# A change to a kernel

A Trainium2 kernel in Tile. Each change is traced through the code before it is run; then its result is given, and at the end why.

## The inputs

From the reference program:

~~~python
D_MODEL = 1024
BATCH = 1
SEQ = 512
DEPTH = 2
HEAD_DIM = 64
D_FF = 2816
ROPE_THETA = 10000.0
NORM_EPS = 1e-6
NEG_INF = -1e30
A_HEADS = 4
A_VDIM = 2 * HEAD_DIM
A_OUT = A_HEADS * A_VDIM
A_QBLOCK = 128
A_SIZES = (2 * A_HEADS * HEAD_DIM, 2 * A_HEADS * HEAD_DIM, A_OUT)
A_COLS = sum(A_SIZES)
B_HEADS = 8
B_DIM = B_HEADS * HEAD_DIM
B_W_RANK = 64
B_A_RANK = 64
B_G_RANK = 128
B_GN_EPS = 64e-5
B_SIZES = (B_DIM, B_DIM, B_DIM, B_W_RANK, B_A_RANK, B_G_RANK)
B_COLS = sum(B_SIZES)
AB_COLS = A_COLS + B_COLS
C_HEADS = 8
C_KV_GROUPS = 2
C_HPG = C_HEADS // C_KV_GROUPS
C_OUT = C_HEADS * HEAD_DIM
C_KVW = C_KV_GROUPS * HEAD_DIM
CMP_BLOCK = 32
CMP_STRIDE = 16
CMP_HIDDEN = 256
SLC_BLOCK = 64
N_SELECT = 16
WINDOW = 512
C_QBLOCK = 64
FORCE_BONUS = 1e4
C_SIZES = (C_OUT, C_KVW, C_KVW, C_KVW, C_KVW, C_KVW, C_KVW, 3 * C_HEADS)
C_COLS = sum(C_SIZES)
D_HEADS = 4
D_QK = 64
D_V = 128
D_OUT = D_HEADS * D_V
D_CHUNK = 64
D_CONV = 4
D_COLS = sum(D_SIZES)
~~~

The reference program's inputs, by name, type and shape:

~~~text
x: float32 [1, 512, 1024]
ffa_norm: float32 [2, 1024]
ffa_gate: float32 [2, 1024, 2816]
ffa_up: float32 [2, 1024, 2816]
ffa_down: float32 [2, 2816, 1024]
mix_norm: float32 [2, 1024]
ffb_norm: float32 [2, 1024]
ffb_gate: float32 [2, 1024, 2816]
ffb_up: float32 [2, 1024, 2816]
ffb_down: float32 [2, 2816, 1024]
ab_w_in: float32 [1, 1024, 3328]
ab_w_out: float32 [1, 1024, 1024]
diff_lam: float32 [1, 4, 64]
diff_subln: float32 [1, 128]
rwkv_mu: float32 [1, 1792]
rwkv_w0: float32 [1, 512]
rwkv_w2: float32 [1, 64, 512]
rwkv_a0: float32 [1, 512]
rwkv_a2: float32 [1, 64, 512]
rwkv_g2: float32 [1, 128, 512]
rwkv_kk: float32 [1, 512]
rwkv_ka: float32 [1, 512]
rwkv_rk: float32 [1, 8, 64]
rwkv_lnw: float32 [1, 512]
rwkv_lnb: float32 [1, 512]
cd_w_in: float32 [1, 1024, 2848]
cd_w_out: float32 [1, 1024, 1024]
nsa_pe_k: float32 [1, 32, 64]
nsa_w1_k: float32 [1, 2048, 256]
nsa_w2_k: float32 [1, 256, 64]
nsa_pe_v: float32 [1, 32, 64]
nsa_w1_v: float32 [1, 2048, 256]
nsa_w2_v: float32 [1, 256, 64]
mlstm_conv_w: float32 [1, 4, 512]
mlstm_conv_b: float32 [1, 512]
mlstm_ig_b: float32 [1, 4]
mlstm_fg_b: float32 [1, 4]
mlstm_norm: float32 [1, 512]
final_norm: float32 [1024]
~~~

## The kernel

This version passes the check below. Parts that the changes do not touch are left out, as marked.

~~~python
import math
from contextlib import ExitStack, contextmanager, nullcontext
import numpy as np
import concourse.bass as bass
import concourse.tile as tile
from concourse import mybir
F32 = mybir.dt.float32
FR = mybir.dt.float32r
BF = mybir.dt.bfloat16
AF = mybir.ActivationFunctionType
ALU = mybir.AluOpType
AX = mybir.AxisListType
P = 128
T = 512
NT = T // P
D = 1024
KD = D // P
DFF = 2816
NF = DFF // P
HF = NF // 2
EPS = 1e-6
NEG = -1e30
LC = 64
NCH = T // LC
EH = math.exp(-0.5)
N_CMP = 31
LEVELS = (2, 4, 8, 16)
def _rope(pos):
    inv = (10000.0 ** (-np.arange(0, 64, 2, dtype=np.float32) / 64)).astype(np.float32)
    ang = np.asarray(pos, np.float32)[:, None] * inv[None, :]
    ang = np.concatenate([ang, ang], axis=-1).astype(np.float32)
    sgn = np.concatenate([-np.ones(32, np.float32), np.ones(32, np.float32)])
    cos, sin = np.cos(ang).T, np.sin(ang).T
    return np.tile(cos, (2, 1)), np.tile(sin, (2, 1)), np.tile(sin * sgn[:, None], (2, 1))
def _pack(parts):
    cols, at = [], {}
    n = 0
    for name, a in parts:
        a = np.asarray(a, np.float32).reshape(P, -1)
        at[name] = (n, a.shape[1])
        n += a.shape[1]
        cols.append(a)
    return np.ascontiguousarray(np.concatenate(cols, axis=1)), at
def _constants():
# ... lines 45 to 47 left out
    main = [
        ("ident", np.eye(P)),
        ("ones", np.ones((P, P))),
        ("causal", np.where(c128[None, :] <= p[:, None], 0.0, NEG)),
# ... lines 52 to 55 left out
    rwkv = [
# ... lines 57 to 61 left out
        ("reset", np.tile((np.arange(T) % LC != 0), (P, 1))),
    ]
    end = 16 * np.arange(N_CMP) + 31
    ccos, csin, _ = _rope(end)
    tok = np.arange(NT)[None, :, None] * P + p[:, None, None]
    valid = np.zeros((P, NT, 32), bool)
    valid[:, :, :N_CMP] = end[None, None, :] <= tok
    nsa = [
        ("ccos", np.concatenate([ccos, np.zeros((P, 1))], axis=1)),
        ("csin", np.concatenate([csin, np.zeros((P, 1))], axis=1)),
        ("cadd", np.where(valid, 0.0, NEG)),
        ("cmul", valid),
    ]
    return {"main": _pack(main), "rope": _pack(rope), "rwkv": _pack(rwkv), "nsa": _pack(nsa)}
CONST = _constants()
HALF = (slice(0, 64), slice(64, 128))
LAM0 = 0.8 - 0.6 * math.exp(-0.3 * 0)
H64 = lambda ap: ap.rearrange("p (c t) -> p c t", t=LC)
BUFS = {
    "": {"raw": 3, "wsp": 3, "tmp": 3},
    "ffn": {"xi": NT, "xn": 2, "fr": 2, "g": 2, "u": 2, "hhi": HF, "hlo": HF, "sum": 2, "shi": 2, "slo": 2},
    "m0": {"rkv": 4, "wag": 2, "tr": 4, "pc": 2, "AR": 2, "Sr0": 2, "Sr1": 2, "X": 3, "Y": 2, "w1": 2, "S": 7, "Sq": 2,
           "bonus": 1, "dq": 1, "dk": 1, "sm_m": 4, "sm_e": 2, "smT": 1, "z": 4, "ss": 2, "junk": 1},
    "m1": {"mqk": 4, "og": 4, "pair": 2, "mz": 3, "nqs": 2, "nk": 2, "nkl": 2, "nv": 2, "ce": 2, "cst": 2, "nz": 3, "ethi": 2,
           "etlo": 2, "sm_m": 2, "sm_e": 5, "mvt": 1, "hid": 3, "junk": 2},
}
BANKS = {"mm": 2, "s": 2, "t": 2, "ov": 1, "ms": 1}
TURNS = ("mm", "s", "t", "ov", "mm", "s", "t", "ms")
STREAMS0 = {"mm": "mm", "pi": "s", "s": "t", "pc": "ov", "py": "ms", "aux": "ms"}
STREAMS1 = {"aux": "ms", **{n: n for n in BANKS}}
AHEAD = {"inv": 200, "chain": 700}
AHEAD1 = {"k": 20, "comp": 100, "head": 50}
ORDER0 = [("in", 0), ("prep", 0), ("in", 1), ("inv", 0), ("din", 0), ("in", 2), ("chain", 0), ("inv", 1), ("attn", 0),
          ("chain", 1), ("in", 3), ("inv", 2), ("chain", 2), ("din", 1), ("out", 0), ("attn", 1), ("din", 2), ("attn", 2),
          ("din", 3), ("inv", 3), ("attn", 3), ("out", 1), ("out", 2), ("chain", 3), ("out", 3)]
ORDER1 = [("v", 0), ("kvc", 0), ("kvc", 1), ("k", 0), ("q", 0), ("q", 1), ("comp", 0), ("gates", 0), ("v", 1), ("q", 2),
          ("q", 3), ("og", 0), ("k", 1), ("nsa", 3), ("qk", 0), ("qk", 1), ("qk", 2), ("nsa", 2), ("og", 1), ("og", 2),
          ("qk", 3), ("og", 3), ("act", 0), ("val", 0), ("head", 0), ("nsa", 1), ("val", 1), ("head", 1), ("nsa", 0), ("val", 2),
          ("head", 2), ("val", 3), ("head", 3), ("outc", 0), ("outm", 0)]
OUT_LAST = ORDER1[-1][0]
PLAN = (("SSSSW", "WWWWWW", "WWWWW", "WWWWWW"), ("SSSWW", "WWWWWW", "WWWWW", "WWWWWW"))
SCALE_DVE = ((1, 1), (3, 1))
class Trunk:
    def __init__(self, ctx, tc, a):
        self.tc, self.nc, self.a = tc, tc.nc, a
        nc = self.nc
        pool = lambda name, bufs, **kw: ctx.enter_context(tc.tile_pool(name=name, bufs=bufs, **kw))
# ... lines 109 to 111 left out
        self.raw = pool("raw", BUFS[""]["raw"])
        self.wsp = pool("wsp", BUFS[""]["wsp"])
        self.tmp = pool("tmp", BUFS[""]["tmp"])
        self.ps = pool("ps", 1, space=bass.MemoryType.PSUM)
# ... lines 116 to 120 left out
        arr, at = CONST["main"]
        main = self.cp.tile([P, arr.shape[1]], F32, name="c_main")
        self.main = lambda name: main[:, at[name][0]:at[name][0] + P]
        self.ident, self.ones, self.causal_t = self.main("ident"), self.main("ones"), self.main("causal_t")
        self.load_main = lambda c0, c1: nc.sync.dma_start(main[:, c0:c1], a["c_main"][:, c0:c1])
        self.eps = self.cp.tile([P, 1], F32, name="eps")
        nc.vector.memset(self.eps, EPS)
        self.identb = self.cp.tile([P, P], BF, name="identb")
        self.causal = self.cp.tile([P, 2 * P], BF, name="causal")
    @contextmanager
    def phase(self, name, streams):
        with self.tc.tile_pool(name=name, bufs=1, reuse_waits="tile") as pool:
            self.pool, self.streams, self.turn, self.bufs = pool, streams, 0, BUFS[name]
            yield pool
    def psum(self, stream="mm"):
        if isinstance(self.streams, dict):
            tag = self.streams[stream]
        elif stream == "aux":
            tag = TURNS[-1]
        else:
            tag = self.streams[self.turn % len(self.streams)]
            self.turn += 1
        return self.ps.tile([P, T], F32, name="ps", tag="ps_" + tag, bufs=BANKS[tag])
    def temp(self):
        return self.tmp.tile([P, T], F32, name="t", tag="t")
    def tile(self, name, shape=(P, T), dt=F32):
        return self.pool.tile(list(shape), dt, name=name, bufs=self.bufs.get(name, 1))
    def behind(self, ins, before):
        for b in before:
            self.tc.add_manual_dep(ins.ins, b.ins.name, mybir.DependencyInfo(
                mybir.DependencyClass.NoSync, mybir.DependencyReason.DATA), reason="table")
        return ins
    def act(self, *args, **kw):
        ins = self.nc.scalar.activation(*args, **kw)
        if self.table is not None:
            self.behind(ins, [self.table])
        self.looked_up.append(ins)
    def use_table(self, name):
        load = self.nc.scalar.preload_act_table_set(name)
        self.table = self.behind(load, self.looked_up)
        self.looked_up = []
    def log_exp_table(self):
        self.use_table("natural_log_exp_and_others")
    def load_const(self, pool, name):
        arr, at = CONST[name]
        t = pool.tile([P, arr.shape[1]], F32, name=f"c_{name}")
        self.nc.sync.dma_start(t, self.a[f"c_{name}"])
        return {k: t[:, o:o + n] for k, (o, n) in at.items()}, at
    def load_vectors(self, rows, dma):
        nc = self.nc
        total = sum(n for _, _, n in rows)
        vr = self.tile("vr", (total, P))
# ... lines 173 to 178 left out
        vecs = self.cp.tile([P, total], F32, name="vecs_" + rows[0][0])
# ... lines 180 to 203 left out
    def vec(self, name, i):
        return self.vecs[name][:, i:i + 1]
    def mm3(self, out, w, x, start, stop):
        mm = self.nc.tensor.matmul
        mm(out, w[0], x[0], start=start, stop=False)
        mm(out, w[0], x[1], start=False, stop=False)
        mm(out, w[1], x[0], start=False, stop=stop)
    def weights(self, srcs, shape, raws=None):
# ... lines 212 to 214 left out
        raw = self.raw.tile([P, D], F32, name="wraw")
# ... lines 216 to 223 left out
    def split_weights(self, raw, shape):
        nc = self.nc
        view = lambda t: t[:, :shape[0] * shape[1]].rearrange("p (k c) -> p k c", k=shape[0])
        hi = self.wsp.tile([P, D], FR, name="whi")
        lo = self.wsp.tile([P, D], FR, name="wlo")
        if len(raw.shape) == 3:
            h, l = view(hi), view(lo)
        else:
            h, l = hi[:, :raw.shape[1]], lo[:, :raw.shape[1]]
        nc.scalar.activation(h, raw, AF.Copy)
        nc.vector.tensor_sub(l, raw, h.bitcast(F32))
        return view(hi), view(lo)
    def column_weights(self, w, *cols):
        if len(cols) == 1 and isinstance(cols[0], int):
            cols = ((0, cols[0], P),)
        return self.weights([(o, w[:, c:c + n].rearrange("(k p) c -> p k c", p=P)) for o, c, n in cols], (KD, P))
    def split_x(self, src, k, scale=None):
        nc = self.nc
        hi = self.xwp.tile([P, T], FR, name="xhi", tag="xhi")
        lo = self.xwp.tile([P, T], FR, name="xlo", tag="xlo")
        if scale is None:
            nc.scalar.activation(hi, src, AF.Copy)
            nc.vector.tensor_sub(lo, src, hi.bitcast(F32))
        else:
            nc.scalar.activation(hi, src, AF.Copy, scale=scale)
            nc.vector.scalar_tensor_tensor(lo, src, scale, hi.bitcast(F32), op0=ALU.mult, op1=ALU.subtract)
        return hi, lo
    def set_x(self, k, xt, norm=None):
        nc = self.nc
        self.x[k], self.norm_next = xt, norm is not None
        self.norm_in = norm
        if norm is not None:
            self.xw[k] = self.split_x(xt, k, norm(k))
        self.add_square(k)
        if k == KD - 1 and norm is not None:
            self.set_rstd(self.norm_place)
    def add_square(self, k):
        nc = self.nc
        sq = self.temp()
        nc.scalar.activation(sq, self.x[k], AF.Square)
        if k == 0:
            self.acc = sq
        else:
            (nc.gpsimd if self.norm_next and self.rstd is not None else nc.vector).tensor_add(self.acc, self.acc, sq)
    def set_rstd(self, place=-70):
        nc = self.nc
        p = self.psum("aux")
        with self.tc.high_priority(place):
            nc.tensor.matmul(p, self.ones, self.acc, start=True, stop=True)
        s = self.temp()
        self.log_exp_table()
        self.act(s, p, AF.Ln, bias=self.eps, scale=1.0 / D)
        self.rstd = self.cp.tile([P, T], F32, name="rstd")
        self.act(self.rstd, s, AF.Exp, scale=-0.5)
    def load_x(self, norm, first=()):
        nc, a = self.nc, self.a
        self.load_main(0, P)
        xs = [self.tile("xi", (P, 2, D))[:, 0] for t in range(NT)]
# ... lines 282 to 285 left out
        ps = [self.psum("mm" if k < KD - 1 else "aux") for k in range(KD)]
# ... lines 287 to 289 left out
        def keep(k):
            self.x[k] = self.xp.tile([P, T], F32, name="x")
            if k % 2:
                nc.vector.tensor_copy(self.x[k], ps[k])
            else:
                nc.scalar.activation(self.x[k], ps[k], AF.Copy)
# ... lines 296 to 303 left out
    def after_load(self):
        nc = self.nc
        self.load_main(P, 4 * P)
        for k in range(KD):
            self.add_square(k)
        self.set_rstd()
        nc.vector.tensor_copy(self.identb, self.ident)
        nc.vector.memset(self.causal[:, :P], 0.0)
        nc.vector.tensor_copy(self.causal[:, P:], self.main("causal"))
        self.late_vectors()
# ... lines 314 to 337 left out
    def hidden8(self, wg, wu, ft, norm, plan):
        nc = self.nc
        ws = [self.ready.pop(0) if self.ready else self.column_weights(w, ft * P) for w in (wg, wu)]
# ... lines 341 to 350 left out
        g = self.tile("g")
        nc.vector.tensor_mul(g, pg, self.rstd)
        self.act(g, g, AF.Silu)
        u = self.tile("u")
# ... lines 355 to 357 left out
    def down_weights(self, wd, dp, hs):
        parts = [hs[i:i + 3] for i in range(0, len(hs), 3)]
        return [(*self.weights([(0, wd[part[0][0] * P:(part[-1][0] + 1) * P, dp * P:dp * P + 256].rearrange(
            "(k p) c -> p k c", p=P))], (len(part), 256)), [h for _, h in part]) for part in parts]
    def down_products(self, out, j, part, cols, first, last):
        hi, lo, hs = part
        for i, h in enumerate(hs):
            self.mm3(out, (hi[:, i, j * P:j * P + P], lo[:, i, j * P:j * P + P]), [t[:, cols] for t in h],
                     first and i == 0, last and i == len(hs) - 1)
    def down(self, wd, dp, hs):
        pd = [self.psum(), self.psum()]
        parts = self.down_weights(wd, dp, hs)
        for part in parts:
            for j, p in enumerate(pd):
                self.down_products(p, j, part, slice(0, T), part is parts[0], part is parts[-1])
        for j, p in enumerate(pd):
            x = self.x[dp + j]
            self.nc.vector.scalar_tensor_tensor(x, p, 0.5, x, op0=ALU.mult, op1=ALU.add)
    def split_hidden(self, u):
        hi, lo = self.tile("hhi", dt=FR), self.tile("hlo", dt=FR)
        self.nc.scalar.activation(hi, u, AF.Copy)
        self.nc.vector.tensor_sub(lo, u, hi.bitcast(F32))
        return hi, lo
    def column_forms(self, norm):
        nc = self.nc
        forms = []
        for k in range(0, KD, 2):
# ... lines 385 to 388 left out
            both = self.tile("xi", (P, 2, D)).rearrange("p a (f t) -> p a f t", f=4)
            hi, lo = both[:, 0].bitcast(FR), both[:, 1].bitcast(FR)
            t = self.tile("sum", (P, D)).rearrange("p (f t) -> p f t", f=4)
# ... lines 392 to 399 left out
    def hidden7(self, wg, wu, ft):
# ... lines 401 to 405 left out
        ru = self.raw.tile([P, D], F32, name="wraw").rearrange("p (k c) -> p k c", k=KD)
# ... lines 407 to 409 left out
        def sums(first, second):
            t = self.tile("sum", (P, D)).rearrange("p (f k c) -> p f k c", f=2, k=4)
            nc.vector.tensor_add(t[:, 0], *first)
            nc.vector.tensor_add(t[:, 1], *(second if len(second) == 2 else (t[:, 0], *second)))
            return t
        def split(t):
            hi, lo = [self.tile(n, (P, D), FR).rearrange("p (f k c) -> p f k c", f=2, k=4) for n in ("shi", "slo")]
            nc.scalar.activation(hi, t, AF.Copy)
            nc.vector.tensor_sub(lo, t, hi.bitcast(F32))
            return [(hi[:, j], lo[:, j]) for j in range(2)]
# ... lines 420 to 428 left out
        def products(out, w, x, first):
            for j in range(4):
                for i, (a, b) in enumerate(((w[0], x[j][0]), (w[0], x[j][1]), (w[1], x[j][0]))):
                    nc.tensor.matmul(out, a[:, j], b, start=first and i + j == 0, stop=i + j == 5, skip_group_check=True)
        gt, ut = self.tile("g"), self.tile("u")
# ... lines 434 to 471 left out
    def project(self, *cols):
        w = self.column_weights(self.w_in, *cols)
        p = self.psum("mm")
        for k in range(KD):
            self.mm3(p, (w[0][:, k], w[1][:, k]), self.xw[k], k == 0, k == KD - 1)
        return p
    def scaled(self, name, *cols, scale=None):
        p = self.project(*cols)
        t = self.tile(name) if name else self.temp()
        if scale is None:
            self.nc.vector.tensor_mul(t, p, self.rstd)
        else:
            self.nc.vector.scalar_tensor_tensor(t, p, scale, self.rstd, op0=ALU.mult, op1=ALU.mult)
        return t
    def out_project(self, w, rows, outs, last, norm, ring=None):
        nc = self.nc
        os_, ws = [], []
        if ring:
            ohi, olo = [self.tile(ring, (P, 2, T), FR).rearrange("p a t -> p (a t)") for _ in range(2)]
        else:
            ohi = self.wsp.tile([P, D], FR, name="whi")
            olo = self.wsp.tile([P, D], FR, name="wlo")
# ... lines 494 to 501 left out
        for d in range(KD):
# ... lines 503 to 507 left out
            if last:
                self.set_x(d, x, norm)
    def out_project4(self, w, r0, rows, outs, parts, last, norm):
        nc = self.nc
        os_ = list(zip(*[sum(t, []) for t in parts]))
# ... lines 513 to 527 left out
    def rope(self, t, out):
        nc = self.nc
        sw = self.temp()
        for b in range(4):
            nc.sync.dma_start(sw[b * 32:b * 32 + 32, :], t[(b ^ 1) * 32:(b ^ 1) * 32 + 32, :])
        nc.vector.tensor_mul(sw, sw, self.trig["sin"])
        nc.vector.tensor_mul(out, t, self.trig["cos"])
        nc.vector.tensor_add(out, out, sw)
        return out
    def to_tokens(self, t, out, stream, rows=P):
        nc = self.nc
        p = self.psum(stream)
        for i in range(NT):
            nc.tensor.transpose(p[:, i * rows:(i + 1) * rows], t[:rows, i * P:(i + 1) * P], self.ident[:rows, :rows])
        nc.scalar.activation(out, p[:, :NT * rows].rearrange("p (a b) -> p a b", b=rows), AF.Copy)
        return out
    def to_columns(self, toks, stream):
        p = self.psum(stream)
        for i, t in enumerate(toks):
            self.nc.tensor.transpose(p[:, i * P:(i + 1) * P], t, self.ident)
        return p
    def softmax_rows(self, score, G, i, z):
# ... lines 550 to 560 left out
        m = self.tile("sm_m", (P, 4))
        nc.vector.tensor_reduce(m[:, :G], s[:, :G * n].rearrange("p (h t) -> p h t", t=n), AX.X, ALU.max, negate=True)
        e = self.tile("sm_e")
# ... lines 564 to 566 left out
    def transpose_rows(self, e, n, stream):
        nc = self.nc
        p = self.psum(stream)
        for j in range(n):
            nc.tensor.transpose(p[:, j * P:(j + 1) * P], e[:, j * P:(j + 1) * P], self.ident)
        t = self.tile("smT", (P, NT, P))
        nc.vector.tensor_copy(t[:, :n, :].rearrange("p a b -> p (a b)"), p[:, :n * P])
        return t
    def mix0(self, norm):
        a = self.a
        self.w_in, w_out = a["ab_w_in"][0], a["ab_w_out"][0]
        with self.phase("m0", STREAMS0):
# ... lines 579 to 582 left out
            self.dkl = [self.tile("dkl", (P, 2, T), FR)]
# ... lines 584 to 609 left out
    def shifted(self, c0, row, name):
        nc = self.nc
        p = self.project(c0)
        pr = self.tile("pr", (P, T + 1))
        nc.vector.memset(pr[:, 0:1], 0.0)
        nc.vector.tensor_mul(pr[:, 1:], p, self.rstd)
        t = self.temp()
        nc.scalar.activation(t, pr[:, :T], AF.Copy, scale=self.vec("mu", row))
        out = self.tile(name)
        nc.vector.scalar_tensor_tensor(out, pr[:, 1:], self.mu1[:, row:row + 1], t, op0=ALU.mult, op1=ALU.add)
        return out
    def rwkv_low(self):
        nc = self.nc
        self.mu1 = self.tile("mu1", (P, 14))
        nc.vector.tensor_scalar(self.mu1, self.vecs["mu"], -1.0, 1.0, op0=ALU.mult, op1=ALU.add)
        self.gneps = self.tile("gneps", (P, 2))
        nc.vector.memset(self.gneps[:, 0:1], 64e-5)
        nc.vector.memset(self.gneps[:, 1:2], 1e-12)
        wa = self.shifted(6 * T, 12, "wa")
        gl = self.shifted(6 * T + P, 13, "gl")
        self.act(wa[:64, :], wa[:64, :], AF.Tanh)
        self.act(gl, gl, AF.Sigmoid)
        return wa, gl
    def rwkv_in(self, hp):
        return {"in": [self.shifted((3 + i) * T + hp * P, 4 * i + hp, "rkv") for i in range(3)]}
    def rwkv_prep(self, hp, R, low):
        nc = self.nc
        mm = nc.tensor.matmul
# ... lines 638 to 641 left out
        wag = R["wag"] = self.tile("wag", (P, 2, P))
# ... lines 643 to 647 left out
        sig = self.tile("tr")
# ... lines 649 to 651 left out
        av = self.tile("tr")
# ... lines 653 to 655 left out
        s = self.tile("tr")
        nc.vector.tensor_tensor_scan(s, K0["reset"], sig, 0.0, ALU.mult, ALU.add)
        end = H64(s)[:, :, LC - 1:LC]
        pc = R["pc"] = self.tile("pc", (P, NCH))
        self.act(pc, end.rearrange("p c o -> p (c o)"), AF.Exp, scale=-EH)
        d = self.tile("tr")
        nc.vector.tensor_sub(H64(d), H64(s), end.to_broadcast([P, NCH, LC]))
        AR = R["AR"] = self.tile("AR", (P, NCH, P))
        BK = R["BK"] = self.tile("BK", (P, NCH, P))
# ... lines 665 to 670 left out
        nc.scalar.activation(sq, k, AF.Square, scale=self.vec("kk", hp))
# ... lines 672 to 689 left out
        bonus = R["bonus"] = self.tile("bonus")
        nc.vector.tensor_mul(bonus, p, v)
    def rwkv_inverse(self, R):
        nc = self.nc
        mm = nc.tensor.matmul
        K0 = self.k0
        AR, BK = R["AR"], R["BK"]
# ... lines 697 to 700 left out
        for j in range(2):
            Sa.append(self.tile(f"Sa{j}", square))
            Sr.append(self.tile(f"Sr{j}", square))
# ... lines 704 to 713 left out
        A, X, Y = [self.tile(n, square) for n in "AXY"]
# ... lines 715 to 719 left out
        def products(lhs, rhs):
            p = self.psum("pi")
            for c in range(NCH):
                for h in HALF:
                    mm(p[h, c * LC:(c + 1) * LC], lhs[h, c, :], rhs[h, c, :], start=True, stop=True)
            return H64(p)
        for li in range(len(LEVELS)):
            yield
            p = products(A, X)
            W = self.tile("W", square)
            nc.vector.tensor_mul(W, p, bc(K0["lev"][:, li * LC:(li + 1) * LC]))
            p = products(Y, W)
            X2, Y2 = self.tile("X", square), self.tile("Y", square)
            nc.vector.tensor_add(X2, X, p)
            nc.vector.transpose(flat(Y2), flat(X2))
            X, Y = X2, Y2
# ... lines 736 to 738 left out
        Q = self.tile("W", square)[:, :, :32]
# ... lines 740 to 752 left out
    def rwkv_chain(self, hp, R, low):
        nc = self.nc
        mm = nc.tensor.matmul
# ... lines 756 to 759 left out
        BT = self.tile("BT", (P, NCH, P))
# ... lines 761 to 765 left out
        UV = self.tile("UV", (P, NCH, P))
        vs = self.tile("BV").rearrange("p (m o t) -> p m o t", o=2, t=LC)
# ... lines 768 to 770 left out
        for w_, src in ((0, v), (1, vs.rearrange("p m o t -> p (m o t)"))):
# ... lines 772 to 783 left out
        BV = self.tile("BV")
        nc.scalar.activation(BV, p, AF.Copy)
        S, Ss = None, []
        for c in range(NCH):
            w1 = BV[:, c * LC:(c + 1) * LC]
            if S is not None:
# ... lines 790 to 792 left out
                w2 = self.tile("w1", (P, LC))
# ... lines 794 to 800 left out
            if c < NCH - 1:
# ... lines 802 to 804 left out
                S2 = self.tile("S", (P, LC))
# ... lines 806 to 808 left out
                else:
                    sd = self.tile("Sq", (P, LC))
# ... lines 811 to 813 left out
                S = S2
        py = self.psum("py")
# ... lines 816 to 823 left out
        y, q = self.tile("BV"), self.tile("W", (P, NCH, LC)).rearrange("p c x -> p (c x)")
# ... lines 825 to 837 left out
        out = self.tile("ob")
        nc.vector.tensor_mul(out, p, y)
        return out
    def diff_lambda(self):
# ... lines 842 to 845 left out
        ls = self.tile("ls", (P, 2))
# ... lines 847 to 849 left out
        self.nlam = self.tile("nlam", (P, 1))
        nc.vector.tensor_sub(self.nlam, ls[:, 1:2], ls[:, 0:1])
        nc.vector.tensor_scalar(self.nlam, self.nlam, -LAM0, None, op0=ALU.add)
        self.sub8 = self.tile("sub8", (P, 1))
        nc.vector.tensor_scalar(self.sub8, self.vec("subln", 0), 1.0 - LAM0, None, op0=ALU.mult)
    def diff_in(self, h):
# ... lines 856 to 858 left out
        q = self.tile("dq", (P, 2, T), FR)
        for c, rows in enumerate(HALF):
# ... lines 861 to 864 left out
        k, kl = self.tile("dk", (P, 2, T), FR), self.dkl[0]
        for c, rows in enumerate(HALF):
# ... lines 867 to 869 left out
        v = self.to_tokens(self.scaled(None, 2 * T + h * P), self.tile("vtok", (P, NT, P)), "s")
        return q, k, kl, v
    def diff_attend(self, q, k, kl, v):
        nc = self.nc
        mm = nc.tensor.matmul
        on = self.tile("on", (P, NT, P))
        for i in range(NT):
            n = (i + 1) * P
            z = self.tile("z", (P, 2))
            def score(c):
                def emit(out, j, start, stop):
                    mm(out, q[:, c, i * P:n], k[:, c, :n], start=start, stop=False)
                    mm(out, q[:, c, i * P:n], kl[:, c, :n], start=False, stop=stop)
                return emit
# ... lines 884 to 887 left out
            nc.vector.tensor_scalar(e0[:, :n], e0[:, :n], z0, None, op0=ALU.mult)
            nc.vector.scalar_tensor_tensor(e0[:, :n], e1[:, :n], z1, e0[:, :n], op0=ALU.mult, op1=ALU.add)
            et = self.transpose_rows(e0, i + 1, "s")
            po = self.psum("s")
            for j in range(i + 1):
                mm(po[:, :P], et[:, j, :], v[:, j, :], start=j == 0, stop=j == i)
            ss = self.tile("ss", (P, 1))
            nc.scalar.activation(on[:, i, :], po[:, :P], AF.Square, accum_out=ss)
            self.act(ss, ss, AF.Ln, bias=self.eps, scale=1.0 / P)
            self.act(ss, ss, AF.Exp, scale=-0.5)
            nc.vector.tensor_scalar(on[:, i, :], po[:, :P], ss, None, op0=ALU.mult)
        p = self.to_columns([on[:, i, :] for i in range(NT)], "s")
        out = self.tile("oa")
        nc.vector.tensor_scalar(out, p, self.sub8, None, op0=ALU.mult)
        return out
    def mix1(self, norm):
        a = self.a
        self.w_in, w_out = a["cd_w_in"][0], a["cd_w_out"][0]
        with self.phase("m1", STREAMS1):
            self.k1, _ = self.load_const(self.pool, "nsa")
            self.trig, _ = self.load_const(self.pool, "rope")
            N, M = {"q": self.tile("nq", (P, 4, T))}, {}
            N["out"], N["blk"] = self.tile("oc", (P, 4, T)), self.tile("blk", (P, 4, P))
            self.nc.gpsimd.memset(N["blk"], 0.0)
            for step, i in ORDER1:
                with self.tc.high_priority(AHEAD1[step]) if AHEAD1.get(step) else nullcontext():
                    self.mix1_step(step, i, N, M, w_out, norm)
    def mix1_step(self, step, i, N, M, w_out, norm):
        if step == "gates":
            M["gates"] = self.mix1_gates()
            N["gates"] = M["gates"][0]
        elif step == "k":
            N["k", i] = self.nsa_keys(self.scaled(None, (768, 1024)[i]))
        elif step == "v":
            N["v", i] = self.nsa_values(self.scaled(None, (896, 1152)[i]))
        elif step == "q":
            self.rope(self.scaled(None, (0, 64 * i, 64), (64, 256 + 64 * i, 64), scale=0.125), N["q"][:, i, :])
        elif step == "kvc":
            N["c", i] = self.compress(self.scaled(None, 512 + i * P), "kv"[i])
        elif step == "comp":
            self.nsa_compress(N)
        elif step == "nsa":
            self.nsa_rows(N, i)
        elif step == "qk":
            M["qk", i] = self.mlstm_in(i)
        elif step == "og":
            M["og", i] = self.scaled("og", 2336 + i * P)
        elif step == "act":
            self.use_table("silu_and_others")
            for t in (M["qk", j] for j in range(4)):
                self.act(t, t, AF.Silu)
            self.use_table("sigmoid_and_others")
            for t in (M["og", j] for j in range(4)):
                self.act(t, t, AF.Sigmoid)
            self.log_exp_table()
        elif step == "val":
            M["vt", i] = self.mlstm_values(i)
        elif step == "head":
            M["om", i] = self.mlstm_head(i, M["gates"], [M["qk", j] for j in range(4)], M["vt", i], M["og", i])
        elif step == "outm":
            parts = [self.halves(self.tile("pair", (P, 2, T), FR)) for _ in range(2)], [[self.tile("mqk", dt=FR)] for _ in range(4)]
            self.out_project4(w_out, T, P, [M["om", k] for k in range(4)], parts, OUT_LAST == step, norm)
        else:
            parts = [[self.halves(self.tile(n, shape, FR)) for _ in range(2)]
                     for n, shape in (("nv", (P, NT, 2, 2, 64)), ("nk", (P, 2, T)))]
            self.out_project4(w_out, 0, 64, [N["out"][:, k] for k in range(4)], parts, OUT_LAST == step, norm)
    def halves(self, t):
        names = " ".join("abcd"[:len(t.shape) - 1])
        t = t.rearrange(f"p {names} -> p ({names})")
        return [t[:, :T], t[:, T:]]
    def mix1_gates(self):
        nc, a = self.nc, self.a
        g = self.scaled(None, (0, 1280, 24), (32, 2328, 4), (64, 2332, 4))
        bias = self.tile("gbias", (P, 1))
        nc.sync.dma_start(bias[32:36, :], a["mlstm_ig_b"].rearrange("o h -> h o"))
        nc.sync.dma_start(bias[64:68, :], a["mlstm_fg_b"].rearrange("o h -> h o"))
        self.act(g[:24, :], g[:24, :], AF.Sigmoid)
        gt = self.to_tokens(g, self.tile("gt", (P, NT, 24)), "s", rows=24)
        li, lf = self.temp()[:4, :], self.temp()[:4, :]
        y, b = self.tile("pm", (P, T + 3))[:4, :T], self.tile("dm")[:4, :]
        m = self.tile("fm", (4, T))
        nc.vector.tensor_scalar(li, g[32:36, :], bias[32:36, :], None, op0=ALU.add)
        nc.vector.tensor_scalar(y, g[64:68, :], bias[64:68, :], None, op0=ALU.add)
        nc.scalar.activation(lf, y, AF.Abs)
        self.log_exp_table()
# ... lines 973 to 980 left out
        ccol = self.to_tokens(li, self.tile("ccol", (P, NT, 4)), "s", rows=4)
        mcol = self.to_tokens(b, self.tile("mcol", (P, NT, 4)), "s", rows=4)
        self.act(mcol, mcol, AF.Exp, scale=-1.0)
        return gt, m, ccol, mcol
    def mlstm_in(self, i):
        nc = self.nc
        p = self.project(1304 + i * P)
        pr = self.tile("pm", (P, T + 3))
        nc.vector.memset(pr[:, :3], 0.0)
        nc.vector.tensor_mul(pr[:, 3:], p, self.rstd)
        t = self.tile("mqk")
        nc.scalar.activation(t, pr[:, :T], AF.Identity, scale=self.vec("cw", i), bias=self.vec("cb", i))
        for j in range(1, 4):
            nc.vector.scalar_tensor_tensor(t, pr[:, j:j + T], self.vec("cw", 4 * j + i), t, op0=ALU.mult, op1=ALU.add)
        return t
    def mlstm_values(self, h):
        v = self.scaled(None, 1816 + h * P)
        vt = self.tile("mvt", (P, NT, P + 1))
        self.nc.vector.memset(vt[:, :, P:], 1.0)
        self.to_tokens(v, vt[:, :, :P], "ms")
        return vt
    def mlstm_head(self, h, gates, qk, vt, og):
        nc = self.nc
        mm = nc.tensor.matmul
        _, m, ccol, mcol = gates
        rows = HALF[h % 2]
        q, k = qk[h // 2][rows], qk[2 + h // 2][rows]
        p = self.psum("ms")
        mm(p, self.ident[:4, h:h + 1].to_broadcast([4, P]), m, start=True, stop=True)
        pm = self.tile("pm", (P, T + 3))[:, :T]
        nc.scalar.activation(pm, p, AF.Copy)
        dm = self.tile("dm")
        nc.vector.tensor_sub(dm.rearrange("p (a b) -> p a b", b=P), pm.rearrange("p (a b) -> p a b", b=P),
                             self.causal_t[:, None, :].to_broadcast([P, NT, P]))
        ws = []
        for r in range(NT):
            s0 = r * P
            if r % 2 == 0:
                pair = self.tile("pair", (P, 2, T))
            w = pair[:, r % 2]
            c = ccol[:, r, h:h + 1]
            self.act(w[:, s0:s0 + P], dm[:, s0:s0 + P], AF.Exp, bias=c, scale=-1.0)
            if r < NT - 1:
                self.act(w[:, s0 + P:], pm[:, s0 + P:], AF.Exp, bias=c, scale=-1.0)
            p = self.psum("ms")
            mm(p[:, s0:], k[:, s0:s0 + P], q[:, s0:], start=True, stop=True)
            nc.vector.scalar_tensor_tensor(w[:, s0:], p[:, s0:], 0.125, w[:, s0:], op0=ALU.mult, op1=ALU.mult)
            ws.append(w)
        hn = self.tile("hn", (P, NT, P))
        z = self.tile("mz", (P, 2, NT))
        for s in range(NT):
            p = self.psum("ms")
            for r in range(s + 1):
                mm(p[:, :P + 1], ws[r][:, s * P:(s + 1) * P], vt[:, r, :], start=r == 0, stop=r == s)
            zs = z[:, 0, s:s + 1]
            nc.scalar.activation(zs, p[:, P:P + 1], AF.Abs)
            nc.vector.tensor_max(zs, zs, mcol[:, s, h:h + 1])
            nc.vector.reciprocal(zs, zs)
            nc.vector.tensor_scalar(hn[:, s, :], p[:, :P], zs, None, op0=ALU.mult)
            junk = self.tile("junk", (P, P))
            nc.scalar.activation(junk, hn[:, s, :], AF.Square, accum_out=z[:, 1, s:s + 1])
        self.act(z[:, 1, :], z[:, 1, :], AF.Ln, bias=self.eps, scale=1.0 / P)
        self.act(z[:, 1, :], z[:, 1, :], AF.Exp, scale=-0.5)
        nc.vector.tensor_mul(hn, hn, z[:, 1, :][:, :, None].to_broadcast([P, NT, P]))
        p = self.to_columns([hn[:, s, :] for s in range(NT)], "ms")
        nc.vector.scalar_tensor_tensor(og, p, self.vec("mn", h), og, op0=ALU.mult, op1=ALU.mult)
        return og
    def compress(self, zt, side):
        nc, a = self.nc, self.a
        z2 = self.tile("pair", (P, 2, T))
        nc.scalar.activation(z2[:64, 0, :], zt[:64, :], AF.Copy)
        nc.sync.dma_start(z2[64:, 0, :T - 1], zt[:64, 1:])
        nc.sync.dma_start(z2[:64, 1, :], zt[64:, :])
        nc.scalar.activation(z2[64:, 1, :T - 1], zt[64:, 1:], AF.Copy)
        pe = self.tile("pe", (P, 16))
        pr = self.tile("pe_raw", (16, P))
        nc.sync.dma_start(pr, a[f"nsa_pe_{side}"][0].rearrange("(m o) d -> m (o d)", o=2))
        p = self.psum("ms")
        nc.tensor.transpose(p[:, :16], pr, self.ident[:16, :16])
        nc.vector.tensor_copy(pe, p[:, :16])
        zs = self.tile("pair", (P, 2, T)).rearrange("p a t -> p (a t)")[:, :32 * N_CMP].rearrange("p (m g n) -> p m g n", m=16, g=2)
        for m in range(16):
            nc.vector.tensor_scalar(zs[:, m], z2[:, :, 2 * m:2 * m + 16 * (N_CMP - 1) + 1:16], pe[:, m:m + 1], None, op0=ALU.add)
        w1 = a[f"nsa_w1_{side}"][0].rearrange("(m p) c -> p m c", p=P)
        ph = self.psum("ms")
        for m0 in range(0, 16, 4):
            w = self.tile("nkl", (P, 2, T)).rearrange("p g t -> p (g t)").rearrange("p (m c) -> p m c", m=4)
            nc.sync.dma_start(w, w1[:, m0:m0 + 4, :])
            for m in range(4):
                nc.tensor.matmul(ph[:2 * N_CMP, :2 * P], zs[:, m0 + m].rearrange("p g n -> p (g n)"), w[:, m, :],
                                 start=m0 + m == 0, stop=m0 + m == 15)
        both = self.tile("hn", (P, NT, P)).rearrange("p a b -> p (a b)")[:2 * N_CMP]
        hx, hr = both[:, :2 * P], both[:, 2 * P:]
        nc.scalar.activation(hx, ph[:2 * N_CMP, :2 * P], AF.Copy)
        nc.scalar.activation(hr, ph[:2 * N_CMP, :2 * P], AF.Square)
        nc.vector.tensor_scalar(hr, hr, 0.044715, 1.0, op0=ALU.mult, op1=ALU.add)
        nc.vector.tensor_mul(hr, hr, hx)
        nc.vector.tensor_scalar(hr, hr, -40.0, None, op0=ALU.max)
        self.act(hr, hr, AF.Exp, scale=-2.0 * math.sqrt(2.0 / math.pi))
        nc.vector.tensor_scalar(hr, hr, 1.0, None, op0=ALU.add)
        nc.vector.reciprocal(hr, hr)
        nc.vector.tensor_mul(hr, hr, hx)
        p = self.psum("ms")
        for i in range(2):
            nc.tensor.transpose(p[:, i * 64:i * 64 + 2 * N_CMP], hr[:, i * P:(i + 1) * P], self.ident[:2 * N_CMP, :2 * N_CMP])
        hid = self.tile("hid", (P, 2, 2 * N_CMP))
        nc.vector.tensor_copy(hid, p[:, :P].rearrange("p (i c) -> p i c", i=2)[:, :, :2 * N_CMP])
        return hid
    def nsa_compress(self, N):
        nc, a = self.nc, self.a
        mm = nc.tensor.matmul
        w2 = self.tile("w2", (P, 2, 3, 64))
        nc.sync.dma_start(w2[:, :, 0, :], a["nsa_w2_k"][0].rearrange("(i p) d -> p i d", p=P))
        nc.sync.dma_start(w2[:, :, 2, :], a["nsa_w2_v"][0].rearrange("(i p) d -> p i d", p=P))
        nc.vector.tensor_scalar(w2[:, :, 1, :32], w2[:, :, 0, 32:], -1.0, None, op0=ALU.mult)
        nc.vector.tensor_copy(w2[:, :, 1, 32:], w2[:, :, 0, :32])
        hid = N["c", 0]
        p = self.psum("ms")
        for w_ in range(2):
            for g in range(2):
                for i in range(2):
                    mm(p[64 * g:64 * g + 64, w_ * 32:w_ * 32 + N_CMP], w2[:, i, w_, :], hid[:, i, g * N_CMP:(g + 1) * N_CMP],
                       start=i == 0, stop=i == 1)
        kcmp = self.tile("kcmp", (P, 2, N_CMP))
        nc.vector.tensor_mul(kcmp[:, 0, :], p[:, :N_CMP], self.k1["ccos"][:, :N_CMP])
        nc.vector.tensor_mul(kcmp[:, 1, :], p[:, 32:32 + N_CMP], self.k1["csin"][:, :N_CMP])
        nc.vector.tensor_add(kcmp[:, 0, :], kcmp[:, 0, :], kcmp[:, 1, :])
        hid = N["c", 1]
        p = self.psum("ms")
        for h in range(4):
            for g in range(2):
                for i in range(2):
                    mm(p[32 * h:32 * h + N_CMP, g * 64:g * 64 + 64], hid[:, i, g * N_CMP:(g + 1) * N_CMP], w2[:, i, 2, :],
                       start=i == 0, stop=i == 1, tile_position=(0, 32 * h))
        vcmp = self.tile("vcmp", (P, 2, 2, 64), FR)
        nc.vector.memset(vcmp.bitcast(F32), 0.0)
        for h in range(4):
            r = slice(32 * h, 32 * h + N_CMP)
            self.stack_parts(vcmp[r], p[r, :P].rearrange("p (g e) -> p g e", g=2))
        N["kcmp"], N["vcmp"] = kcmp, vcmp
    def stack_parts(self, out, p):
        self.nc.scalar.activation(out[..., 0, :], p, AF.Copy)
        self.nc.vector.tensor_sub(out[..., 1, :], p, out[..., 0, :].bitcast(F32))
    def split_rows(self, p, name, shape):
        hi, lo = [self.tile(name + n, shape, FR) for n in ("hi", "lo")]
        self.nc.scalar.activation(hi, p, AF.Copy)
        self.nc.vector.tensor_sub(lo, p, hi.bitcast(F32))
        return hi, lo
    def nsa_values(self, t):
        p = self.psum("t")
        for i in range(NT):
            self.nc.tensor.transpose(p[:, i * P:(i + 1) * P], t[:, i * P:(i + 1) * P], self.ident)
        v = self.tile("nv", (P, NT, 2, 2, 64), FR)
        self.stack_parts(v, p.rearrange("p (a g d) -> p a g d", a=NT, g=2))
        return v
    def nsa_keys(self, t):
# ... lines 1137 to 1140 left out
        k, lo = self.tile("nk", (P, 2, T), FR), self.tile("nkl", (P, 2, T), FR)
        for g, rows in enumerate(HALF):
            nc.gpsimd.memset(lo[HALF[1 - g], g, :].bitcast(F32), 0.0)
            nc.vector.tensor_sub(lo[rows, g, :], t[rows], hi[rows].bitcast(F32))
        for g in range(2):
            for rows in HALF:
                nc.gpsimd.dma_start(k[rows, g, :], hi[HALF[g]])
        return k, lo
    def nsa_queries(self, N, i, g):
        nc = self.nc
        q = N["q"][HALF[g], :, i * P:(i + 1) * P]
        out = self.tile("nqs", (P, 4, P), FR)
        nc.scalar.activation(out[HALF[g]], q, AF.Copy)
        nc.vector.tensor_sub(out[HALF[1 - g]], q, out[HALF[g]].bitcast(F32))
        return out
    def nsa_rows(self, N, i):
        nc = self.nc
        mm = nc.tensor.matmul
        flat = lambda v: v.rearrange("p s d -> p (s d)")
        cmp = self.nsa_compressed(N, i)
        for g in range(2):
            po = self.psum("ov")
            for part in cmp[g]:
                mm(po, flat(N["vcmp"][:, g]), part, start=part is cmp[g][0], stop=False)
# ... lines 1165 to 1171 left out
    def nsa_selected(self, N, b, i, g, q, po):
        nc = self.nc
        mm = nc.tensor.matmul
# ... lines 1175 to 1177 left out
        G = max(1, NT // (i + 1))
        es = []
        for h in range(0, 4, G):
            hh = 4 * g + h
            z = self.tile("nz", (P, 4))[:, :G]
            def score(out, j, start, stop):
                mm(out, q[:, h + j, :], k[:, g, :n], start=start, stop=False)
                mm(out, q[:, h + j, :], kl[:, g, :n], start=False, stop=stop)
# ... lines 1186 to 1202 left out
    def nsa_compressed(self, N, i):
        nc = self.nc
        mm = nc.tensor.matmul
# ... lines 1206 to 1208 left out
        e = self.tile("ce", (P, 8, N_CMP))
# ... lines 1210 to 1216 left out
        st = self.tile("cst", (P, 2, 8))
# ... lines 1218 to 1235 left out
    def finish_part(self, k, tiles):
        nc = self.nc
        if k == 0:
            self.xo = [self.tile("xi", (P, 2, D)) for _ in range(2)]
        xn = self.tile("xn")
        cols = slice(tiles[0] * P, (tiles[-1] + 1) * P)
        nc.scalar.activation(xn[:, cols], self.x[k][:, cols], AF.Copy, scale=self.vec("fin", k))
        p = self.psum()
        for t in tiles:
            nc.tensor.transpose(p[:, t * P:(t + 1) * P], xn[:, t * P:(t + 1) * P], self.ident)
        for t in tiles[::2]:
            nc.vector.tensor_copy(self.xo[t // 2][:, :, k * P:(k + 1) * P], p[:, t * P:(t + 2) * P].rearrange("p (t f) -> p t f", f=P))
    def finish(self, out, tiles):
# ... lines 1249 to 1253 left out
        r = self.tile("fr", (P, NT))[:, :n]
# ... lines 1255 to 1263 left out
def tile_trunk(tc, a, out):
    with ExitStack() as ctx:
        tr = Trunk(ctx, tc, a)
        norm = lambda name, layer: (lambda k: tr.vec(name, KD * layer + k))
        for layer in range(2):
            tr.norm_place = -20
            tr.ffn(a["ffa_gate"][layer], a["ffa_up"][layer], a["ffa_down"][layer], norm("mix", layer),
                   norm("ffa", 0) if layer == 0 else None)
            tr.norm_place = -70
            (tr.mix0, tr.mix1)[layer](norm("ffb", layer))
            tr.ffn(a["ffb_gate"][layer], a["ffb_up"][layer], a["ffb_down"][layer], norm("ffa", 1) if layer == 0 else None,
                   out=out if layer == 1 else None)
_INS = ['x', 'ffa_norm', 'ffa_gate', 'ffa_up', 'ffa_down', 'mix_norm', 'ffb_norm', 'ffb_gate', 'ffb_up', 'ffb_down',
# ... lines 1277 to 1280 left out
_OUTS = [((1, 512, 1024), 'float32')]
def kernel(**inputs):
# ... lines 1283 to 1290 left out
    for name, a in given.items():
        arrays[f"in_{name}_dram"] = a
        aps[name] = nc.dram_tensor(f"in_{name}_dram", a.shape, _mybir.dt.from_np(a.dtype), kind="ExternalInput").ap()
    (shape, dtype), = _OUTS
    out = nc.dram_tensor("out_0_dram", shape, _mybir.dt.from_np(np.dtype(dtype)), kind="ExternalOutput").ap()
# ... lines 1296 to 1300 left out
~~~

## The check

Each version is built for the chip and then run in the instruction-level simulator with its race detector on. The run must end, and the outputs must be finite and agree with the reference within bounds. A version can fail by a data race, a semaphore race, a deadlock, NaN or inf, wrong values, a read of memory that it has not written, or a refusal by the build. The simulator fills memory that was never written with NaN and refuses most reads of bytes that still belong to an earlier tile. Tile gives a tile its slot at its first write; tiles of one tag take their slots in the order in which the code first writes them, while other ready work may be reordered; a deadlock over slots is found when the kernel is built.

## Change 1, to the kernel above

~~~diff
--- before.py
+++ after.py
@@ -82,8 +82,8 @@
     "ffn": {"xi": NT, "xn": 2, "fr": 2, "g": 2, "u": 2, "hhi": HF, "hlo": HF, "sum": 2, "shi": 2, "slo": 2},
     "m0": {"rkv": 4, "wag": 2, "tr": 4, "pc": 2, "AR": 2, "Sr0": 2, "Sr1": 2, "X": 3, "Y": 2, "w1": 2, "S": 7, "Sq": 2,
            "bonus": 1, "dq": 1, "dk": 1, "sm_m": 4, "sm_e": 2, "smT": 1, "z": 4, "ss": 2, "junk": 1},
-    "m1": {"mqk": 4, "og": 4, "pair": 2, "mz": 3, "nqs": 2, "nk": 2, "nkl": 2, "nv": 2, "ce": 2, "cst": 2, "nz": 3, "ethi": 2,
-           "etlo": 2, "sm_m": 2, "sm_e": 5, "mvt": 1, "hid": 3, "junk": 2},
+    "m1": {"mqk": 4, "og": 4, "pair": 2, "mz": 3, "pe": 2, "pe_raw": 2, "nqs": 2, "nk": 2, "nkl": 2, "nv": 2, "ce": 2, "cst": 2, "nz": 3, "ethi": 2,
+           "etlo": 2, "sm_m": 2, "sm_e": 5, "mvt": 1, "junk": 2},
 }
 BANKS = {"mm": 2, "s": 2, "t": 2, "ov": 1, "ms": 1}
 TURNS = ("mm", "s", "t", "ov", "mm", "s", "t", "ms")
@@ -94,10 +94,10 @@
 ORDER0 = [("in", 0), ("prep", 0), ("in", 1), ("inv", 0), ("din", 0), ("in", 2), ("chain", 0), ("inv", 1), ("attn", 0),
           ("chain", 1), ("in", 3), ("inv", 2), ("chain", 2), ("din", 1), ("out", 0), ("attn", 1), ("din", 2), ("attn", 2),
           ("din", 3), ("inv", 3), ("attn", 3), ("out", 1), ("out", 2), ("chain", 3), ("out", 3)]
-ORDER1 = [("v", 0), ("kvc", 0), ("kvc", 1), ("k", 0), ("q", 0), ("q", 1), ("comp", 0), ("gates", 0), ("v", 1), ("q", 2),
+ORDER1 = [("v", 0), ("kvc", 0), ("k", 0), ("q", 0), ("q", 1), ("comp", 0), ("gates", 0), ("v", 1), ("q", 2),
           ("q", 3), ("og", 0), ("k", 1), ("nsa", 3), ("qk", 0), ("qk", 1), ("qk", 2), ("nsa", 2), ("og", 1), ("og", 2),
-          ("qk", 3), ("og", 3), ("act", 0), ("val", 0), ("head", 0), ("nsa", 1), ("val", 1), ("head", 1), ("nsa", 0), ("val", 2),
-          ("head", 2), ("val", 3), ("head", 3), ("outc", 0), ("outm", 0)]
+          ("qk", 3), ("og", 3), ("act", 0), ("val", 0), ("head", 0), ("nsa", 1), ("val", 1), ("nsa", 0), ("head", 1), ("val", 2),
+          ("val", 3), ("head", 2), ("outc", 0), ("head", 3), ("outm", 0)]
 OUT_LAST = ORDER1[-1][0]
 PLAN = (("SSSSW", "WWWWWW", "WWWWW", "WWWWWW"), ("SSSWW", "WWWWWW", "WWWWW", "WWWWWW"))
 SCALE_DVE = ((1, 1), (3, 1))
@@ -923,7 +923,8 @@
         elif step == "q":
             self.rope(self.scaled(None, (0, 64 * i, 64), (64, 256 + 64 * i, 64), scale=0.125), N["q"][:, i, :])
         elif step == "kvc":
-            N["c", i] = self.compress(self.scaled(None, 512 + i * P), "kv"[i])
+            self.nc.gpsimd.memset(N["out"], 0.0)
+            N["c"] = self.compress([self.scaled(None, 512 + j * P) for j in range(2)], N["out"].rearrange("p a t -> p (a t)"))
         elif step == "comp":
             self.nsa_compress(N)
         elif step == "nsa":
@@ -1045,34 +1046,40 @@
         p = self.to_columns([hn[:, s, :] for s in range(NT)], "ms")
         nc.vector.scalar_tensor_tensor(og, p, self.vec("mn", h), og, op0=ALU.mult, op1=ALU.mult)
         return og
-    def compress(self, zt, side):
+    def compress(self, zts, buf):
         nc, a = self.nc, self.a
-        z2 = self.tile("pair", (P, 2, T))
-        nc.scalar.activation(z2[:64, 0, :], zt[:64, :], AF.Copy)
-        nc.sync.dma_start(z2[64:, 0, :T - 1], zt[:64, 1:])
-        nc.sync.dma_start(z2[:64, 1, :], zt[64:, :])
-        nc.scalar.activation(z2[64:, 1, :T - 1], zt[64:, 1:], AF.Copy)
-        pe = self.tile("pe", (P, 16))
-        pr = self.tile("pe_raw", (16, P))
-        nc.sync.dma_start(pr, a[f"nsa_pe_{side}"][0].rearrange("(m o) d -> m (o d)", o=2))
-        p = self.psum("ms")
-        nc.tensor.transpose(p[:, :16], pr, self.ident[:16, :16])
-        nc.vector.tensor_copy(pe, p[:, :16])
-        zs = self.tile("pair", (P, 2, T)).rearrange("p a t -> p (a t)")[:, :32 * N_CMP].rearrange("p (m g n) -> p m g n", m=16, g=2)
-        for m in range(16):
-            nc.vector.tensor_scalar(zs[:, m], z2[:, :, 2 * m:2 * m + 16 * (N_CMP - 1) + 1:16], pe[:, m:m + 1], None, op0=ALU.add)
-        w1 = a[f"nsa_w1_{side}"][0].rearrange("(m p) c -> p m c", p=P)
-        ph = self.psum("ms")
+        zs = buf.rearrange("p (w m g n) -> p w m g n", w=2, m=16, g=2)
+        w1 = []
+        for w_, (zt, side) in enumerate(zip(zts, "kv")):
+            z2 = self.tile("pair", (P, 2, T))
+            nc.scalar.activation(z2[:64, 0, :], zt[:64, :], AF.Copy)
+            nc.sync.dma_start(z2[64:, 0, :T - 1], zt[:64, 1:])
+            nc.sync.dma_start(z2[:64, 1, :], zt[64:, :])
+            nc.scalar.activation(z2[64:, 1, :T - 1], zt[64:, 1:], AF.Copy)
+            pe = self.tile("pe", (P, 16))
+            pr = self.tile("pe_raw", (16, P))
+            nc.sync.dma_start(pr, a[f"nsa_pe_{side}"][0].rearrange("(m o) d -> m (o d)", o=2))
+            p = self.psum("ms")
+            nc.tensor.transpose(p[:, :16], pr, self.ident[:16, :16])
+            nc.vector.tensor_copy(pe, p[:, :16])
+            for m in range(16):
+                nc.vector.tensor_scalar(zs[:, w_, m, :, :N_CMP], z2[:, :, 2 * m:2 * m + 16 * (N_CMP - 1) + 1:16],
+                                        pe[:, m:m + 1], None, op0=ALU.add)
+            w1.append(a[f"nsa_w1_{side}"][0].rearrange("(m p) c -> p m c", p=P))
+        ph = self.psum("ov")
         for m0 in range(0, 16, 4):
-            w = self.tile("nkl", (P, 2, T)).rearrange("p g t -> p (g t)").rearrange("p (m c) -> p m c", m=4)
-            nc.sync.dma_start(w, w1[:, m0:m0 + 4, :])
+            ws = []
+            for w_ in range(2):
+                ws.append(self.tile("nkl", (P, 2, T)).rearrange("p g t -> p (g t)").rearrange("p (m c) -> p m c", m=4))
+                nc.sync.dma_start(ws[w_], w1[w_][:, m0:m0 + 4, :])
             for m in range(4):
-                nc.tensor.matmul(ph[:2 * N_CMP, :2 * P], zs[:, m0 + m].rearrange("p g n -> p (g n)"), w[:, m, :],
-                                 start=m0 + m == 0, stop=m0 + m == 15)
-        both = self.tile("hn", (P, NT, P)).rearrange("p a b -> p (a b)")[:2 * N_CMP]
+                for w_, rows in enumerate(HALF):
+                    nc.tensor.matmul(ph[rows, :2 * P], zs[:, w_, m0 + m].rearrange("p g n -> p (g n)"), ws[w_][:, m, :],
+                                     start=m0 + m == 0, stop=m0 + m == 15)
+        both = self.tile("hn", (P, NT, P)).rearrange("p a b -> p (a b)")
         hx, hr = both[:, :2 * P], both[:, 2 * P:]
-        nc.scalar.activation(hx, ph[:2 * N_CMP, :2 * P], AF.Copy)
-        nc.scalar.activation(hr, ph[:2 * N_CMP, :2 * P], AF.Square)
+        nc.scalar.activation(hx, ph[:, :2 * P], AF.Copy)
+        nc.scalar.activation(hr, ph[:, :2 * P], AF.Square)
         nc.vector.tensor_scalar(hr, hr, 0.044715, 1.0, op0=ALU.mult, op1=ALU.add)
         nc.vector.tensor_mul(hr, hr, hx)
         nc.vector.tensor_scalar(hr, hr, -40.0, None, op0=ALU.max)
@@ -1082,9 +1089,9 @@
         nc.vector.tensor_mul(hr, hr, hx)
         p = self.psum("ms")
         for i in range(2):
-            nc.tensor.transpose(p[:, i * 64:i * 64 + 2 * N_CMP], hr[:, i * P:(i + 1) * P], self.ident[:2 * N_CMP, :2 * N_CMP])
-        hid = self.tile("hid", (P, 2, 2 * N_CMP))
-        nc.vector.tensor_copy(hid, p[:, :P].rearrange("p (i c) -> p i c", i=2)[:, :, :2 * N_CMP])
+            nc.tensor.transpose(p[:, i * P:(i + 1) * P], hr[:, i * P:(i + 1) * P], self.ident)
+        hid = self.tile("hid", (P, 2, 2, 64))
+        nc.vector.tensor_copy(hid.rearrange("p i w c -> p (i w c)"), p[:, :2 * P])
         return hid
     def nsa_compress(self, N):
         nc, a = self.nc, self.a
@@ -1094,23 +1101,23 @@
         nc.sync.dma_start(w2[:, :, 2, :], a["nsa_w2_v"][0].rearrange("(i p) d -> p i d", p=P))
         nc.vector.tensor_scalar(w2[:, :, 1, :32], w2[:, :, 0, 32:], -1.0, None, op0=ALU.mult)
         nc.vector.tensor_copy(w2[:, :, 1, 32:], w2[:, :, 0, :32])
-        hid = N["c", 0]
+        hid = N["c"][:, :, 0]
         p = self.psum("ms")
         for w_ in range(2):
             for g in range(2):
                 for i in range(2):
-                    mm(p[64 * g:64 * g + 64, w_ * 32:w_ * 32 + N_CMP], w2[:, i, w_, :], hid[:, i, g * N_CMP:(g + 1) * N_CMP],
+                    mm(p[64 * g:64 * g + 64, w_ * 32:w_ * 32 + N_CMP], w2[:, i, w_, :], hid[:, i, g * 32:g * 32 + N_CMP],
                        start=i == 0, stop=i == 1)
         kcmp = self.tile("kcmp", (P, 2, N_CMP))
         nc.vector.tensor_mul(kcmp[:, 0, :], p[:, :N_CMP], self.k1["ccos"][:, :N_CMP])
         nc.vector.tensor_mul(kcmp[:, 1, :], p[:, 32:32 + N_CMP], self.k1["csin"][:, :N_CMP])
         nc.vector.tensor_add(kcmp[:, 0, :], kcmp[:, 0, :], kcmp[:, 1, :])
-        hid = N["c", 1]
+        hid = N["c"][:, :, 1]
         p = self.psum("ms")
         for h in range(4):
             for g in range(2):
                 for i in range(2):
-                    mm(p[32 * h:32 * h + N_CMP, g * 64:g * 64 + 64], hid[:, i, g * N_CMP:(g + 1) * N_CMP], w2[:, i, 2, :],
+                    mm(p[32 * h:32 * h + N_CMP, g * 64:g * 64 + 64], hid[:, i, g * 32:g * 32 + N_CMP], w2[:, i, 2, :],
                        start=i == 0, stop=i == 1, tile_position=(0, 32 * h))
         vcmp = self.tile("vcmp", (P, 2, 2, 64), FR)
         nc.vector.memset(vcmp.bitcast(F32), 0.0)
~~~

### Trace

**Step 1. The hunks in order.**
- BUFS["m1"]: "pe" and "pe_raw" go from 1 to 2, and the "hid" entry (3) goes, so it defaults to 1. "mvt" stays 1.
- ORDER1: ("kvc", 1) is removed. The tail becomes val 0, head 0, nsa 1, val 1, nsa 0, head 1, val 2, val 3, head 2, outc, head 3, outm.
- mix1_step "kvc": a gpsimd memset of N["out"] (tag "oc"), then one call of compress for both sides, with N["out"] as buffer.
- compress: both sides in one pass. zs lives in N["out"], `ph` moves to PSUM tag "ov", two "nkl" tiles are held per m0, and the two sides land on partitions 0-63 and 64-127.
- Transposes become 128 by 128, and `hid` becomes (P, 2, 2, 64).
- nsa_compress: `N["c"][:, :, 0]` and `[:, :, 1]`, with columns `g * 32:g * 32 + N_CMP`.

**Step 2. Buffer counts and space.** "pe_raw" adds 512 bytes and "pe" adds 64. "hid" went from 3 x 496 to 1 x 1024 bytes. The net growth is near 100 bytes, and the total cannot be formed from the printed lines. One `hid` is now made, so one slot is enough.

**Step 3. Does zs fit, and is every byte written?** "oc" is (P, 4, T), which is 2048 elements. w 2 x m 16 x g 2 leaves n = 32. The write `zs[:, w_, m, :, :N_CMP]` covers 31 of 32, and column 31 comes from `memset(N["out"], 0.0)`. The source is `z2[:, :, 2 * m:2 * m + 16 * (N_CMP - 1) + 1:16]`. For m = 0 the indices are 0 to 480, for m = 7 they are 14 to 494, and for m = 15 they are 30 to 510. The shifted halves are written over 0 to 510 (`:T - 1`), so index 511, unwritten there, is never read. Memset, tensor_scalar and matmul touch one tracked tile, so Tile orders gpsimd, vector and tensor. This closes.

**Step 4. Does the padded row give NaN?** A zero zs column gives a zero row of `ph`. Square is 0, the affine gives 1, times hx is 0, max with -40 is 0, exp is 1, plus 1 is 2, the reciprocal is 0.5, times hx is 0. The value stays finite.

**Step 5. Two open groups in one bank.** `ph[rows, :2 * P]` with rows 0-63 and 64-127, start at m0 + m == 0 for each, interleaved. Would the second start clear the first's bits? The Trainium skill's PSUM page states that `first_mm` clears the bank only over the 32-partition quadrants written, and that groups in different quadrants of one bank are independent. M = 64 gives quadrants 0-1 and 2-3, so neither touches the other. Both use all 128 contraction rows, so they are not different row tiles. Output width is 256 fp32, half a bank. All 128 partitions of columns 0-255 are written before the Copy and Square read them.

**Step 6. Slots within compress.** Two zts are temps, out of 3 "t" slots, and compress takes no further temp. z2 uses "pair" twice with 2 slots. The "ms" bank holds the pe transpose for w_ = 0, is copied out, then w_ = 1, then the final transposes, each finished before the next. `ph` holds "ov" (1 bank) until Square, and no other "ov" tile is written meanwhile. "nkl": m0 = 0 takes both slots. At m0 = 4 ws[0] needs the release of the first ws[0], whose last matmul is m = 3 of the previous trip, already in code order. m0 = 12 is the same. The later "k" steps come after. No cycle here.

**Step 7. Index agreement.** The transpose puts hr row w*64 + g*32 + n in column i*128 + the same number. `hid.rearrange("p i w c -> p (i w c)")` matches p[:, :2 * P]. `hid[:, i, g * 32:g * 32 + N_CMP]` after selecting w then picks the right 31 entries. The values agree.

**Step 8. N["out"] reused by nsa rows.** The lines of nsa_rows that write N["out"] are left out. They come after compress in code and write the same tile, so Tile orders them after the matmuls that read zs. nsa 3, 2, 1 and 0 all precede outc.

**Step 9. The tail of ORDER1.** Does val 3 before head 2 have room? mlstm_values does `vt = self.tile("mvt", (P, NT, P + 1))`, and BUFS keeps `"mvt": 1`. Code order:
- val 0, head 0: vt0 is written, read by head 0, released.
- val 1, nsa 0, head 1: vt1 is released after head 1. nsa 0 uses no "mvt".
- val 2: vt2 takes the only slot. Its last readers are head 2's `mm(p[:, :P + 1], ws[r][:, s * P:(s + 1) * P], vt[:, r, :], ...)`.
- val 3: vt3's first write is `memset(vt[:, :, P:], 1.0)`, which needs vt2's slot, so it waits for head 2.

A wait alone would not be fatal if head 2 could run past it.

**Step 10. Can head 2 proceed while val 3 waits?** After the memset, val 3 calls `self.to_tokens(v, vt[:, :, :P], "ms")`. That makes p on tag "ps_ms", where BANKS gives `"ms": 1`, and writes it with transposes. p is freed only after `nc.scalar.activation(out, p[...], AF.Copy)`, whose out is vt3. That activation needs vt3's slot.

head 2 begins with `p = self.psum("ms")` and every later product of it also takes "ms". These tiles are first written in code order after val 3's p, so head 2's first one needs val 3's p released.

The chain: head 2's "ms" tile waits for val 3's p; val 3's p waits for the activation into vt3; vt3 waits for vt2's release; vt2's release waits for head 2's matmuls at s = 0 to 3, which need "ms". The cycle is closed.

**Step 11. Does anything break it?** `AHEAD1` gives "head" priority 50, but priority does not change the order in which tiles of one tag get slots. STREAMS1 maps "ms" to "ms", so no other bank serves. With reuse_waits="tile" the pool still has one buffer for "mvt", by `self.bufs.get(name, 1)`. Nothing printed opens the cycle.

**Step 12. Remaining place: outc before head 3.** It takes "nv" and "nk" tiles after nsa 0, the last printed nsa step, and OUT_LAST is still "outm". out_project4 is mostly left out, and no fault shows.

**Step 13. Weighing.** The rewrite of compress holds up in shape, padding and PSUM bits. The reordered tail puts val 3 ahead of head 2 with a single "mvt" slot and a single "ms" bank. This holds on every schedule, because both tags are served in code order. The forecast is a deadlock over slots, found when the kernel is built, before any value is computed.

Verdict before the run: it deadlocks (chance of passing: 4 in 100).

### Result

The version deadlocked.

~~~text
DeadlockException: Deadlock detected!
Tile mvt_17702 (needed by I-17703, InstMemset from kernel.py::1000) is waiting for a slot of tag 'mvt' (without tag= or offset=, a tile's tag is its name) of pool 'm1' (bufs=1); all of that tag's slots are held by mvt_17661.
Tile ps_17710 (needed by I-17711, InstMatmult from kernel.py::1010) is waiting for a slot of tag 'ps_ms' of pool 'ps' (bufs=1); all of that tag's slots are held by ps_17704.
Tile whi_18173 (needed by I-18175, InstActivation from kernel.py::233) is waiting for a slot of tag 'whi' (without tag= or offset=, a tile's tag is its name) of pool 'wsp' (bufs=3); all of that tag's slots are held by whi_18030, whi_18077, whi_18125.
Tile wraw_18350 (needed by I-18351, InstDMACopy from kernel.py::222) is waiting for a slot of tag 'wraw' (without tag= or offset=, a tile's tag is its name) of pool 'raw' (bufs=3); all of that tag's slots are held by wraw_18171, wraw_18230, wraw_18236.
If the tiles on a line above must be live at the same time, raise bufs= for their tag or give some of them another tag.
  line 1303, in kernel: with _tile.TileContext(nc) as tc:
~~~

## Trying a fix

Steps 9 and 10 found it: mvt_17702 wants the slot of mvt_17661, and ps_17710 wants the "ps_ms" bank of ps_17704. The whi and wraw lines are likely later work stalled behind them. Reordering cures it; a second "mvt" slot would add 2080 bytes.

~~~diff
--- before.py
+++ after.py
@@ -98,5 +98,5 @@
           ("q", 3), ("og", 0), ("k", 1), ("nsa", 3), ("qk", 0), ("qk", 1), ("qk", 2), ("nsa", 2), ("og", 1), ("og", 2),
           ("qk", 3), ("og", 3), ("act", 0), ("val", 0), ("head", 0), ("nsa", 1), ("val", 1), ("nsa", 0), ("head", 1), ("val", 2),
-          ("val", 3), ("head", 2), ("outc", 0), ("head", 3), ("outm", 0)]
+          ("head", 2), ("val", 3), ("outc", 0), ("head", 3), ("outm", 0)]
 OUT_LAST = ORDER1[-1][0]
 PLAN = (("SSSSW", "WWWWWW", "WWWWW", "WWWWWW"), ("SSSWW", "WWWWWW", "WWWWW", "WWWWWW"))
~~~

With head 2 before val 3, head 2 takes the "ms" bank with no unfinished val 3 ahead of it, releases the "mvt" slot, and val 3 then fills both. The joint compress and outc before head 3 stay. No slot or byte is added. The risks left are a fault in left-out lines of out_project4 and wrong values in the new compress, whose indices and padding check out. Chance of passing: 88 in 100.

The patched version passed the check.

The run confirms that the reordered tail cures the fault in the build and that the joint compress gives values within the bounds; the patched version was not run on a chip. It gives up val 3 ahead of head 2. With one "mvt" slot the copy into val 3's `vt` could not have overlapped head 2's reads of val 2's `vt` in either order. Another place to mend is `"mvt": 1`, raised to 2; no run tested that. Calling the "whi" and "wraw" lines later work rests partly on left-out lines.

## Why change 1 failed

The deciding rule comes from the check's description and the code: tiles of one tag get their slots in the order in which the code first writes them, and a slot is free only after its holder's last access. `"mvt": 1` and `"ms": 1` leave one slot each.

Before the change, each `("val", i)` was followed by its `("head", i)` before the next `val`, so no later val's PSUM tile held the "ms" bank while an earlier head still needed it.

On a chip. The build stops while the instructions are being ordered, so no program exists and nothing reaches a chip.

The trace in hindsight. The forecast was right. Steps 9 and 10 decided it, and they hold.

Steps 8 and 12 rest partly on left-out lines of nsa_rows and out_project4. The patched version keeps the new compress and `("outc", 0)` before `("head", 3)`, and it passed, so no fault there shows in the simulator.

To carry over. When a step order is changed, check whether a producer moved ahead of an earlier consumer waits for a slot that this consumer must release, here "mvt", while it holds the last slot of another tag, here the "ms" bank, that the consumer needs before it can release the first.
